# A change to a kernel

A Trainium2 kernel in raw Bass. Each change is traced through the code before it is run; then its result is given, and at the end why.

## The inputs

From the reference program:

~~~python
D_MODEL = 1024
BATCH = 1
SEQ = 512
DEPTH = 2
HEAD_DIM = 64
N_GROUP_HEADS = 4
GROUP_WIDTH = N_GROUP_HEADS * HEAD_DIM
MIX_WIDTH = 4 * GROUP_WIDTH
MLA_Q_RANK = 256
MLA_KV_RANK = 128
MLA_NOPE = 64
MLA_ROPE = 32
MLA_V = 64
SWA_KV_HEADS = 2
SWA_WINDOW = 128
IDX_HEADS = 8
IDX_DIM = 32
DSA_TOPK = 256
FOX_HEADS = 4
D_FF = 4 * D_MODEL
ROPE_THETA = 10000.0
Q_BLOCK = 128
EPS = 1e-6
IN_SPLITS = (
    MLA_Q_RANK, MLA_KV_RANK, MLA_ROPE,
    GROUP_WIDTH, SWA_KV_HEADS * HEAD_DIM, SWA_KV_HEADS * HEAD_DIM,
    GROUP_WIDTH, GROUP_WIDTH, GROUP_WIDTH, IDX_HEADS * IDX_DIM, IDX_DIM, IDX_HEADS,
    GROUP_WIDTH, GROUP_WIDTH, GROUP_WIDTH, FOX_HEADS,
)
IN_WIDTH = sum(IN_SPLITS)
DEPTH_2 = 1
DN_HEADS = 8
DN_DK = 128
DN_DV = 128
DN_QK_WIDTH = DN_HEADS * DN_DK
DN_WIDTH = DN_HEADS * DN_DV
CONV_K = 4
CHUNK = 64
DIL_CONFIGS = ((128, 1), (512, 4), (2048, 16))
HEADS_PER_GROUP = 4
ATTN_HEADS = HEADS_PER_GROUP * len(DIL_CONFIGS)
ATTN_HEAD_DIM = 64
def setup_inputs(seed=0):
    out = dict(first_inputs(seed))
    for name, value in second_inputs(seed + 1).items():
        if name != "x":
            out[name + "_2"] = value
    return out
def setup_inputs(seed=0):
    import zlib
    import numpy as np
    out = dict(_drawn_inputs(seed))
    spreads = {}
    factors = {'mla_q_norm': 8.0,
     'mla_kv_norm': 5.834,
     'swa_sinks': 8.0,
     'fox_b_f': 2.816,
     'norm_w_2': 6.739,
     'ada_b_2': 7.878,
     'a_log_2': 2.984,
     'dn_norm_w_2': 8.0,
     'final_norm_w_2': 2.79}
    for name, (base, spread) in spreads.items():
        noise = np.random.default_rng([zlib.crc32(name.encode()), seed]).standard_normal(out[name].shape)
        drawn = base * np.exp(spread * noise) if base else spread * noise
        out[name] = __import__('jax').numpy.asarray(drawn.astype(out[name].dtype))
    for name, factor in factors.items():
        out[name] = (out[name] * factor).astype(out[name].dtype)
    return out
~~~

## The kernel

This version passes the check below. Parts that the changes do not touch are left out, as marked.

~~~python
import itertools
from contextlib import ExitStack, contextmanager
import numpy as np
import concourse.bass as bass
from concourse import mybir
F32 = mybir.dt.float32
F32R = mybir.dt.float32r
BF16 = mybir.dt.bfloat16
ACT = mybir.ActivationFunctionType
ALU = mybir.AluOpType
AX_X = mybir.AxisListType.X
P = 128
S = 512
D = 1024
T = S // P
# ... lines 16 to 55 left out
        self.split = ctx.enter_context(nc.semaphore("weights_split"))
# ... lines 57 to 111 left out
def stage(nc, names):
    with ExitStack() as ctx:
        sems = [ctx.enter_context(nc.semaphore(n)) for n in names.split()]
        yield sems
        clear(nc, sems)
# ... lines 117 to 124 left out
def spread(ap, axis, n):
    ap = ap.unsqueeze(axis)
    shape = list(ap.shape)
    shape[axis] = n
    return ap.broadcast_to(shape)
Q_NORM, KV_NORM, PER_LAYER = 0, 2, 4
def opening(nc, sb, psum, weights, x, operand, small, a):
    ident = sb("ident", [P, P])
# ... lines 133 to 263 left out
    def __init__(self, psum, x, weights, ident, eps, small, work, operand, sems, again=None):
        self.SLOTS = work.shape[1] - 1
        self.psum, self.x, self.weights, self.ident, self.eps = psum, x, weights, ident, eps
        self.rows, self.gain, self.operand = work[:, 0:self.SLOTS, :], work[:, self.SLOTS, :], operand
# ... lines 268 to 331 left out
    def turn(self, pe, t):
        pe.wait_ge(self.scaled, t + 1)
        if t >= 2:
            pe.wait_ge(self.high_rows, 2 * (t - 1))
            pe.wait_ge(self.low_rows, 2 * (t - 1))
        for b in range(2):
            for k in range(4):
                mm = pe.transpose(self.bank(t, b)[:, k, :], self.rows[:, t % self.SLOTS, (4 * b + k) * P:(4 * b + k + 1) * P],
                                  self.ident[:])
            mm.then_inc(self.turned, 1)
# ... lines 342 to 365 left out
    def products(self, pe, start, lhs, chunks, per_half, written=None, freed=None, between=None):
        psum, weights = self.psum, self.weights
# ... lines 368 to 400 left out
    def add(self, dve, c, t, end, gate=None):
# ... lines 402 to 465 left out
def attention(nc, psum, jobs, stores, ident, ident_half, probs, probs_t, o_rows, stats, sems, besides=None):
    (scored, found, shifted, powered, turned, copied_act, copied_dve, valued, normed, flipped, stored, stored_low,
     dve_own, act_own, besides_done) = sems
# ... lines 469 to 472 left out
    TB, OUT = 4, 6
# ... lines 474 to 639 left out
def product_by_tokens(pe, psum, bank, weights, lhs, n_items, chunks, written=None, k=0):
    for i in range(n_items):
        w = weights.take(pe)
        for kk in range(w[0].shape[1]):
# ... lines 644 to 657 left out
        for h, bank in enumerate(banks):
# ... lines 659 to 724 left out
def layers(nc, psum, x, operand, weights, consts, vectors, plans, small, besides_last, a):
    ident, ones, causal, (ident_half, causal_half, window), gate_forms, eps = consts
    all_gains, all_sinks, all_forget_bias = vectors
    table_rows = nc.inline_tensor(tables(), name="position_tables")
    for l, (_, n_out, n_down) in enumerate(plans):
        lay = ExitStack()
        def sb(name, shape, ctx=lay, dtype=F32):
            return ctx.enter_context(nc.sbuf_tensor(f"{name}_{l}", shape, dtype))
# ... lines 733 to 806 left out
        self.psum, self.weights, self.turned_x, self.hidden, self.n, self.start = psum, weights, turned_x, hidden, n, start
# ... lines 808 to 849 left out
def half_mlp(nc, psum, x, weights, turned_x, hidden, n, work, per_half, beside=None):
# ... lines 851 to 889 left out
def final_half_mlp(nc, psum, x, weights, operand, hidden, n, work, per_half, ident, eps, small, gain_row, beside=None):
# ... lines 891 to 977 left out
    for i, (size, step) in enumerate(((64, 1), (32, 2))):
# ... lines 979 to 989 left out
    for kind, which in FRONT:
# ... lines 991 to 1000 left out
FRONT_ORDER = (
# ... lines 1002 to 1008 left out
    base = weights.taken
    order = FRONT_ORDER
# ... lines 1011 to 1255 left out
            def dense():
                for kind, which, i, last, slot, d in steps():
                    weights.low(dve, base + d)
                    if kind == "tokens" and which == "C" and last:
                        dve.wait_ge(weights.items_done, base + d + 1)
                        for t in range(T // 2, T):
                            dve.tensor_copy(values[:, t, 264:V_MLA], psum[:, 4 + t, 0:V_MLA - 264]).then_inc(stored_dve, 1)
                    yield
            def rope():
                def turn(i, tile, bank):
                    x, tmp = turned[:, tile, :], gate_work[:, i, :]
                    dve.wait_ge(permuted, i + 1)
                    own(dve.tensor_tensor(tmp, psum[:, bank, :], sin_32, ALU.mult))
                    own(dve.tensor_tensor(x, x, cos_32, ALU.mult))
                    dve.tensor_tensor(x, x, tmp, ALU.add).then_inc(roped_dve, 1)
# ... lines 1271 to 1378 left out
def select_keys(chosen, kept, best):
    per_tile = 2 * TOP_K // 8 + 1
    def step(dve, i):
# ... lines 1382 to 1389 left out
def layer_jobs(turned, values, gates, chosen, causal, window, sinks):
    jobs = []
    for group in JOB_ORDER:
        for pair in range(2):
            for t, h in itertools.product(range(T), (2 * pair, 2 * pair + 1)):
                r = 64 * (h % 2)
                w = (t + 1) * P
                q, k0, blocks = slice(t * P, w), 0, list(range(t + 1))
# ... lines 1398 to 1405 left out
                elif group == "b":
                    blocks = list(range(max(t - 1, 0), t + 1))
# ... lines 1408 to 1432 left out
H = 8
# ... lines 1434 to 1464 left out
def conv_projection(nc, psum, weights, turned_x, parts, rows, conv_cols, pick, head_vecs, work, end, keep):
    before, squares, soft = work
# ... lines 1467 to 1469 left out
    NB, SQ, BETA, DECAY = 4, 7, 5, 6
# ... lines 1471 to 1559 left out
def normalize_and_spread(nc, psum, parts, rows, ident, k_tok, v_tok, tok_cols, last_decay, work,
                         row_stats):
    SQ = 7
    norms, = row_stats
    exps, lasts, restart, split = work
# ... lines 1565 to 1567 left out
    with stage(nc, "dve_own q_done root_ready spread_done scaled k_turned stored_act stored_dve rows_exp lasts_ready "
# ... lines 1569 to 1587 left out
        def _(dve):
# ... lines 1589 to 1597 left out
            def part(ap, a):
                return ap.rearrange("p (n a c) -> p n a c", a=2, c=half)[:, :, a, :]
            first, second = lasts[:, 0:2 * T:2], lasts[:, 1:2 * T:2]
# ... lines 1601 to 1654 left out
def woven(order, **programs):
    for name in order:
        if name in programs:
            next(programs[name], None)
    for program in programs.values():
# ... lines 1660 to 1690 stand in the diff
    order = delta_order()
    def heads(ap):
        return ap.rearrange("p (h c) -> p h c", h=HG)
    def column(hh):
# ... lines 1695 to 1757 stand in the diff
                sp.dma_start(spilled[c], staging[:, c % SLOTS, :]).then_inc(spilled_slot[c % SLOTS], 16)
            def dense():
                for p in range(pairs):
                    for m in range(KD):
                        if m % (KD // 2) == 0:
                            weights.send(sp, start + 2 * p + 2 * m // KD + 1)
                        if m == 3 and p:
                            spill(2 * p - 1)
                        if m == KD - 1:
# ... lines 1767 to 1773 stand in the diff
        def _(pe):
            def form():
# ... lines 1776 to 1809 stand in the diff
                            c = slice(at + hh * P, at + (hh + 1) * P)
                            mm = pe.matmul(psum[:, 0, column(hh)], lms[lv][:, column(hh)], x_m[:, c], start=True, stop=True)
                        mm.then_inc(y_done, 1)
                        yield
                        pe.wait_ge(y_copied, j + 1)
                        if lv:
                            pe.wait_ge(refined, j)
                        for hh in range(HG):
# ... lines 1818 to 1820 left out
                            mm = pe.matmul(psum[:, 2, column(hh)], y[:, column(hh)], x_t[:, c], start=True, stop=True)
                        mm.then_inc(z_done, 1)
                        yield
# ... lines 1824 to 1830 stand in the diff
                        mm = pe.matmul(psum[:, 1, column(hh)], scaled_k[:, column(hh)], x_t[:, c], start=True, stop=True)
                    mm.then_inc(solved, 1)
                    yield
            def scan():
                def read(i):
                    t, g = i // G, i % G
                    tile = slice(t * P, (t + 1) * P)
                    pe.wait_ge(stored, i + 1)
                    pe.wait_ge(q_decayed, i + 1)
# ... lines 1840 to 1846 stand in the diff
                        pe.matmul(psum[:, OUT, column(hh)], q_t[:, HG * g + hh, tile], state[:, HG * g + hh, :],
                                  start=(hh == 0), stop=False, skip_group_check=True)
                def products_of(i):
                    t, g = i // G, i % G
                    if t:
                        pe.wait_ge(u_ready, i - 1)
                    else:
# ... lines 1854 to 1867 stand in the diff
                        hc = slice(h * P, (h + 1) * P)
                        if t < T - 1:
                            mm = pe.matmul(psum[:, ADDED, column(hh)], k_tok[:, t, hc], v_tok[:, t, hc], start=True,
                                           stop=True)
                    mm.then_inc(products, 1)
# ... lines 1873 to 1878 left out
            def dense():
                for p in range(pairs):
                    for i in range(2):
                        w = weights.take(pe)
                        for h in range(2):
                            if i == 0 and p:
                                pe.wait_ge(evicted, 2 * (p - 1) + h + 1)
                            for kk in range(KD // 2):
# ... lines 1887 to 1889 left out
                                if kk == KD // 2 - 1:
                                    if h:
                                        weights.used(mm)
                                    elif i:
                                        mm.then_inc(chunk_done, 1)
# ... lines 1895 to 1897 left out
        @block.scalar
        def _(act):
# ... lines 1900 to 1926 stand in the diff
                    for lv in range(2):
                        act.wait_ge(y_done, 2 * i + lv + 1)
                        for hh in range(HG):
                            h = HG * g + hh
                            copy = act.activation(y[:, column(hh)], psum[:, 0, column(hh)], ACT.Copy,
                                                  scale=tok_cols[:, 0, t, h:h + 1])
                        copy.then_inc(y_copied, 1)
# ... lines 1934 to 1942 stand in the diff
                    t, g = i // G, i % G
                    yield
                    act.wait_ge(products, i + 1)
                    act.activation(v_tok[:, t, HG * g * P:HG * (g + 1) * P], psum[:, OUT, :],
                                   ACT.Copy).then_inc(o_stored, 1)
                    yield
            def evict(c):
                if c >= SLOTS:
                    act.wait_ge(spilled_slot[c % SLOTS], 16 * (c // SLOTS))
                act.activation(staging[:, c % SLOTS, :], psum[:, DENSE + c % 2, :], ACT.Copy).then_inc(evicted, 1)
            def dense():
                for p in range(pairs):
                    for m in range(KD):
                        if m % (KD // 2) == 0:
                            weights.high(act, start + 2 * p + 2 * m // KD)
                        if m == 1 and p:
                            act.wait_ge(weights.items_done, start + 2 * p)
                            evict(2 * p - 1)
                        if m == 3 * KD // 4:
                            act.wait_ge(chunk_done, p + 1)
                            evict(2 * p)
# ... lines 1964 to 2018 stand in the diff
                    for lv in range(2):
                        yield
                        dve.wait_ge(z_done, 2 * i + lv + 1)
                        if lv == 0:
# ... lines 2023 to 2028 stand in the diff
                    t, g = i // G, i % G
                    c = slice(HG * P * g, HG * P * (g + 1))
                    if t:
                        dve.wait_ge(read_state, i - 1)
                        dve.tensor_tensor(v_tok[:, t, c], v_tok[:, t, c], psum[:, READ, :], ALU.subtract).then_inc(u_ready, 1)
                    yield
                    dve.wait_ge(products, i + 1)
                    for hh in range(HG):
# ... lines 2037 to 2040 left out
                        if t:
                            dve.scalar_tensor_tensor(out=state[:, h, :], in0=state[:, h, :],
                                                     scalar=last_decay[:, h, t:t + 1], in1=added, op0=ALU.mult,
                                                     op1=ALU.add).then_inc(state_ready, 1)
# ... lines 2045 to 2047 left out
            def dense():
                for p in range(pairs):
                    for m in range(KD):
                        if m % (KD // 2) == 0:
                            weights.low(dve, start + 2 * p + 2 * m // KD)
                        yield
            woven(order, form=form(), base=base(), level=level(), scan=scan(), dense=dense())
        @block.gpsimd
        def _(pool):
            def decay_queries(i):
                t, g = i // G, i % G
                hs = slice(HG * g, HG * (g + 1))
                tile = slice(t * P, (t + 1) * P)
                pool.wait_ge(exp_ready, i + 1)
                pool.tensor_tensor(q_t[:, hs, tile], q_t[:, hs, tile], heads(eg), ALU.mult).then_inc(q_decayed, 1)
            def operands(i):
# ... lines 2064 to 2094 stand in the diff
    end = start + n
    act_before = [sum(1 for e in epilogues[:c] if e[0] == "act") for c in range(n + 1)]
    dve_before = [c - act_before[c] for c in range(n + 1)]
# ... lines 2098 to 2141 left out
def second_items(w_in, w_proj_a, w_proj_b, w_out):
    one = lambda w: w.rearrange("o r c -> (o r) c")
    win, wa, wb, wout = (one(w) for w in (w_in, w_proj_a, w_proj_b, w_out))
    KB = wb.shape[0] // P
# ... lines 2146 to 2153 left out
def second_part(nc, psum, x, turned_x, weights, consts, vectors, masks, plan, small, out, a):
    ident, ones, causal, (ident_half, causal_half, window), gate_forms, eps = consts
    cols, conv_cols, head_vecs, gate_row, silu_c = vectors
    decay_mask, level_masks, pick, window_incl_half, residues_half = masks
    _, n_conv, n_out, KB = plan
    n_conv += weights.taken
    with ExitStack() as all2:
        def sb(name, shape, ctx=all2, dtype=F32):
            return ctx.enter_context(nc.sbuf_tensor(name, shape, dtype))
        qk = sb("qk", [P, 2 * H, S])
        v_tok = sb("v_tok", [P, T, D])
        x_kept = nc.dram_tensor("x_kept", [P, T, D], F32, kind="Internal")
        spilled = nc.dram_tensor("spilled", [2 * H + KB, P, S], F32, kind="Internal")
# ... lines 2167 to 2174 stand in the diff
                v_t = sb("v_t", [P, H, S], ctx)
                with ExitStack() as c2:
                    conv_projection(nc, psum, weights, turned_x, (q_t, k_t, v_t), heads_rows, conv_cols, pick, head_vecs,
                                    (sb("before", [P, 3, S + 3], c2), scratch, sb("soft", [H, 2, S], c2)), n_conv,
                                    (x, x_kept))
                k_tok = sb("k_tok", [P, T, D], ctx)
                normalize_and_spread(nc, psum, (q_t, k_t, v_t), heads_rows, ident, k_tok, v_tok, tok_cols,
                                     last_decay, (x[0:H, 0, :].rearrange("p (a s) -> p a s", a=2),
# ... lines 2183 to 2202 stand in the diff
            q = sb("q_dilated", [P, KB, S], ctx)
            stats = sb("stats_2", [P, 5, 2 * GROUPS * 2 * T], ctx)
            y = x[:].rearrange("p t d -> p (t d)").rearrange("p (c s) -> p c s", s=S)[:, 0:KB, :]
# ... lines 2206 to 2223 left out
PROJECT_ORDER = ("dense dense gated dense gated dense gated dense gated dense gated dense gated dense gated dense gated dense gated "
                 "dense gated dense dense gated dense dense dense dense dense dense").split()
def projected_and_gated(nc, psum, weights, operand, o_tok, z, y_pair, gate_a, junk, spilled, cols, ident, o_stats, v_t, q, k, v, C):
    base = weights.taken
    pairs = 3 * C // 2
    N_STATS = T * H
    order = PROJECT_ORDER
# ... lines 2231 to 2240 left out
            def dense():
                for d in range(2 * pairs):
                    weights.send(sp, base + d + 1)
                    if d == 12:
                        sp.wait_ge(turned, H)
                        sp.dma_start(gate_a, spilled[H:2 * H].rearrange("c p s -> p c s")).then_inc(gate_landed, 16)
                    yield
# ... lines 2248 to 2252 left out
            def dense():
                for p in range(pairs):
                    if p >= 2:
                        pe.wait_ge(stored, 2 * (p - 1))
                    for i in range(2):
                        w = weights.take(pe)
                        for h in range(2):
                            for kk in range(KD // 2):
                                kc = i * (KD // 2) + kk
                                mm = product(pe, psum[:, 2 * (p % 2) + h, :], [w[j][:, kk, h * P:(h + 1) * P] for j in (0, 1)],
                                             [operand[:, kc, j, :] for j in (0, 1)], start=(kc == 0), stop=(kc == KD - 1))
                        weights.used(mm)
                        yield
# ... lines 2266 to 2344 left out
            def dense():
                for d in range(2 * pairs):
                    weights.low(dve, base + d)
                    yield
# ... lines 2349 to 2373 left out
def dilated_attention(nc, psum, q, k, v, y, stats, C, window_incl, causal, residues, ident, ident_half, sb):
    jobs = []
    for g in range(GROUPS):
        for pair in range(2):
            for b, i in itertools.product(range(T), (2 * pair, 2 * pair + 1)):
                c = 2 * g + i // 2
                r = 64 * (i % 2)
                blocks = [b] if g else list(range(max(b - 1, 0), b + 1))
# ... lines 2382 to 2392 left out
GATE_ORDER = "dense merge dense merge dense merge dense merge dense merge dense merge dense merge dense".split()
def gate_and_merge_weights(nc, psum, weights, operand, gate_b, z, spilled_z, y, y_pair, stats, lse, top, pair, ident, C):
    base = weights.taken
    order = GATE_ORDER
# ... lines 2397 to 2449 left out
            def dense():
                for p in range(KD // 2):
                    for i in range(2):
                        weights.high(act, base + 2 * p + i)
                        if i:
                            act.wait_ge(weights.items_done, base + 2 * p + 2)
                            for h in range(2):
                                act.activation(gate_b[:, 2 * p + h, :], psum[:, 2 * (p % 2) + h, :],
                                               ACT.Sigmoid).then_inc(stored, 1)
                        yield
# ... lines 2460 to 2480 left out
            def dense():
                for d in range(KD):
                    weights.low(dve, base + d)
                    yield
# ... lines 2485 to 2569 left out
def program(nc, a, out):
    with ExitStack() as ctx:
        def sb(name, shape, dtype=F32, ctx=ctx):
            return ctx.enter_context(nc.sbuf_tensor(name, shape, dtype))
        psum = ctx.enter_context(nc.psum_tensor("psum", [P, 8, 512], F32))
# ... lines 2575 to 2582 left out
        masks = (sb("decay_mask", [P, P]), sb("level_masks", [P, len(LEVELS), P]), sb("pick", [P, 31]),
                 sb("window_incl_half", [P, 2 * P], BF16),
                 sb("residues_half", [P, P], BF16))
# ... lines 2586 to 2615 left out
~~~

## The check

Each version is built for the chip and then run in the instruction-level simulator with its race detector on. The run must end, and the outputs must be finite and agree with the reference within bounds. A version can fail by a data race, a semaphore race, a deadlock, NaN or inf, wrong values, a read of memory that it has not written, or a refusal by the build. The simulator fills memory that was never written with NaN and refuses most reads of bytes that still belong to an earlier tile. The race detector takes semaphore waits and drains, with what follows from them, as order. Queue order serves between TensorE's matmuls and transposes, except in the row-tile case below; on another engine it does not order a compute instruction's write after an earlier compute instruction's read, whatever the distance. It also counts as data races, when nothing orders them, two engines on one PSUM bank and 32-partition quadrant, reads included; two matmuls from different row tiles of one tiling mode into one bank and quadrant; and two Pool instructions in which different Q7 cores both read or both write the same 16 partitions, the cores being counted from each operand's start partition. A wait on an engine's compute instruction covers its earlier compute instructions. Most reads of SBUF or PSUM bytes last written under another tensor's name are refused, padding included.

## Change 1, to the kernel above

~~~diff
--- before.py
+++ after.py
@@ -1660,31 +1660,29 @@
         for _ in program:
             pass
 SIZE = 32
-PROBLEMS = H * P // SIZE
+BLOCKS = S // SIZE
 PIVOTS = SIZE - 1
+G_UNITS = 2 * T
 def delta_order():
-    two = ["base", "base", "dense"]
-    lead = ("form dense form dense dense out dense dense dense".split() + two * 5 + ["form"] + two + two + ["form", "out"]
-            + two * 8 + ["base", "back", "dense", "dense"])
-    unit = ("level base base dense level dense base level base base dense level dense base level base base base "
-            "dense").split()
-    period = unit + unit + "read base base dense read base base products base dense products base dense".split()
-    follow = two + two + "base base base back form dense form dense out dense".split()
-    names = {"read": "scan", "products": "scan"}
-    order = list(lead)
+    order = []
     for t in range(T):
-        order += [s for s in period if s != "base" or t + 1 < T]
-        if t + 1 < T:
-            order += [s for s in follow if s not in ("form", "out") or t + 2 < T]
-    return [names.get(s, s) for s in order]
+        order += "form dense form dense".split()
+        if t:
+            order += ["out"]
+    order += "form dense out dense dense dense dense".split()
+    order += "base base dense base dense".split() * 10 + "base turn back".split() + ["dense"] * 7
+    for i in range(G_UNITS):
+        order += ("level scan dense level dense scan level dense dense level dense level dense reload").split()
+    return order
 def delta(nc, psum, weights, turned_x, spilled, staging, q_t, k_t, k_tok, v_tok, rows, tok_cols, last_decay,
           decay_mask, level_masks, ident, work, scratch, n_dense):
-    lt, attn, x_m, x_t, y, eg, lms, state, blocks, inverse, inverse_t, outer, beta = work
-    beta_rows, block_rows, image_m, image_t = scratch
-    dec, vb = y, eg
+    lt, x_m, x_t, y, eg, lms, state, blocks, inverse, outer, beta = work
+    beta_rows, block_rows, inverse_out, inverse_t_out = scratch
+    decs, vb, inverse_t = (y, lms[1]), eg, blocks
     G, HG = 2, 4
     N = T * G
     NH = H
+    NB = P // SIZE
     READ, OUT, ADDED, DENSE, SLOTS = 3, 4, 5, 6, 3
     start = weights.taken
     pairs = n_dense // 2
@@ -1695,63 +1693,69 @@
         return slice(hh * P, (hh + 1) * P)
     def diagonal(ap, b):
         return ap.rearrange("p (h c) -> p h c", c=P)[b * SIZE:(b + 1) * SIZE, :, b * SIZE:(b + 1) * SIZE]
-    def of_image(image, b):
-        return image[b * SIZE:(b + 1) * SIZE].rearrange("r h c -> h r c")[:, :, b * SIZE:(b + 1) * SIZE]
+    def slot(i):
+        return lt[:, i * HG * P:(i + 1) * HG * P]
+    def attn(i):
+        t, g = i // G, i % G
+        return k_t[:, HG * g:HG * (g + 1), t * P:(t + 1) * P]
     def matrix(ap):
         return ap.rearrange("p (r c) -> p r c", r=SIZE)
     def updated(i):
         return HG * min(i, G * (T - 1))
-    with stage(nc, "blank beta_out beta_in formed argued decayed exp_ready lower_ready attn_ready q_decayed blocks_out "
-                   "blocks_in inverted inverse_turned images_out images_in level_ready y_done y_copied z_done x_refined "
+    with stage(nc, "beta_out beta_in formed argued decayed exp_ready lower_ready attn_ready q_decayed blocks_out "
+                   "blocks_in inverted inverse_turned inverse_stored images_0 images_1 level_ready y_done y_copied z_done x_refined "
                    "refined v_ready k_ready k_decayed solved stored dve_own read_state u_ready products o_stored "
-                   "state_ready chunk_done evicted spilled_0 spilled_1 spilled_2") as (
-            blank, beta_out, beta_in, formed, argued, decayed, exp_ready, lower_ready, attn_ready, q_decayed, blocks_out,
-            blocks_in, inverted, inverse_turned, images_out, images_in, level_ready, y_done, y_copied, z_done, x_refined,
-            refined, v_ready, k_ready, k_decayed, solved, stored, dve_own, read_state, u_ready, products, o_stored,
-            state_ready, chunk_done, evicted, spilled_0, spilled_1, spilled_2), nc.Block() as block:
+                   "state_ready cleared chunk_done evicted spilled_0 spilled_1 spilled_2") as (
+            beta_out, beta_in, formed, argued, decayed, exp_ready, lower_ready, attn_ready, q_decayed, blocks_out,
+            blocks_in, inverted, inverse_turned, inverse_stored, images_0, images_1, level_ready, y_done, y_copied, z_done,
+            x_refined, refined, v_ready, k_ready, k_decayed, solved, stored, dve_own, read_state, u_ready, products, o_stored,
+            state_ready, cleared, chunk_done, evicted, spilled_0, spilled_1, spilled_2), nc.Block() as block:
         spilled_slot = (spilled_0, spilled_1, spilled_2)
-        NB = P // SIZE
+        images_in = (images_0, images_1)
         @block.sync
         def _(sp):
             def out():
                 for t in range(T):
                     if t == 0:
-                        sp.dma_start(beta_rows[:], rows[:, 0, :]).then_inc(beta_out, 16)
-                        sp.wait_ge(blank, 2)
-                        sp.dma_start(image_m.rearrange("r h c -> r (h c)"), x_m).then_inc(images_out, 16)
-                        sp.dma_start(image_t.rearrange("r h c -> r (h c)"), x_t).then_inc(images_out, 16)
-                        sp.wait_ge(beta_out, 16)
-                        for b in range(NB):
-                            sp.dma_start(beta[b * NH:(b + 1) * NH], beta_rows.rearrange(
-                                "h (t b i) -> b h t i", t=T, b=NB)[b]).then_inc(beta_in, 16)
-                    else:
-                        sp.wait_ge(blocks_in, 16 * t)
+                        sp.dma_start(beta_rows.rearrange("n h i -> h n i"),
+                                     rows[:, 0, :].rearrange("h (n i) -> h n i", i=SIZE)).then_inc(beta_out, 16)
                     sp.wait_ge(lower_ready, G * (t + 1))
                     for b in range(NB):
-                        sp.dma_start(block_rows[b].rearrange("h j i -> j h i"),
-                                     diagonal(lt[:, (t % 2) * NH * P:(t % 2 + 1) * NH * P], b)).then_inc(blocks_out, 16)
+                        sp.dma_start(block_rows[NB * t + b].rearrange("h j i -> j h i"),
+                                     diagonal(lt[:, t * NH * P:(t + 1) * NH * P], b)).then_inc(blocks_out, 16)
+                    if t == 0:
+                        sp.wait_ge(beta_out, 16)
+                        sp.dma_start(beta, beta_rows.rearrange("n h i -> (n h) i")).then_inc(beta_in, 16)
                     sp.wait_ge(blocks_out, 16 * NB * (t + 1))
-                    if t:
-                        sp.wait_ge(inverted, t)
-                    sp.dma_start(blocks, block_rows.rearrange("b h j i -> (b h) (j i)")).then_inc(blocks_in, 16)
-                    yield
+                    part = slice(t * NB * NH, (t + 1) * NB * NH)
+                    sp.dma_start(blocks[part], block_rows.rearrange("n h j i -> (n h) (j i)")[part]).then_inc(blocks_in, 16)
+                    yield
+            def load(i):
+                t, g = i // G, i % G
+                for b in range(NB):
+                    for image, source in ((x_m, inverse_out), (x_t, inverse_t_out)):
+                        sp.dma_start(diagonal(image[:, g * HG * P:(g + 1) * HG * P], b),
+                                     source[NB * t + b, HG * g:HG * (g + 1)].rearrange("h r c -> r h c")
+                                     ).then_inc(images_in[g], 16)
             def back():
-                for t in range(T):
-                    sp.wait_ge(inverted, t + 1)
-                    if t == 0:
-                        sp.wait_ge(images_out, 32)
-                    else:
-                        sp.wait_ge(images_in, 32 * t)
-                    for b in range(NB):
-                        sp.dma_start(of_image(image_m, b), matrix(inverse)[b * NH:(b + 1) * NH]).then_inc(images_out, 16)
-                    sp.wait_ge(inverse_turned, t + 1)
-                    for b in range(NB):
-                        sp.dma_start(of_image(image_t, b), matrix(inverse_t)[b * NH:(b + 1) * NH]).then_inc(images_out, 16)
-                    sp.wait_ge(images_out, 32 + 2 * 16 * NB * (t + 1))
-                    sp.wait_ge(solved, G * t)
-                    sp.wait_ge(refined, 2 * G * t)
-                    sp.dma_start(x_m, image_m.rearrange("r h c -> r (h c)")).then_inc(images_in, 16)
-                    sp.dma_start(x_t, image_t.rearrange("r h c -> r (h c)")).then_inc(images_in, 16)
+                first, rest = slice(0, NB * NH), slice(NB * NH, BLOCKS * NH)
+                sp.wait_ge(inverted, 1)
+                for part in (first, rest):
+                    sp.dma_start(inverse_out.rearrange("n h r c -> (n h) (r c)")[part], inverse[part]
+                                 ).then_inc(inverse_stored, 16)
+                sp.wait_ge(inverse_turned, 1)
+                for part in (first, rest):
+                    sp.dma_start(inverse_t_out.rearrange("n h r c -> (n h) (r c)")[part], inverse_t[part]
+                                 ).then_inc(inverse_stored, 16)
+                sp.wait_ge(inverse_stored, 64)
+                sp.wait_ge(cleared, 2)
+                for g in range(G):
+                    load(g)
+                yield
+            def reload():
+                for i in range(G, N):
+                    sp.wait_ge(cleared, 2 * (i - 1) + 2)
+                    load(i)
                     yield
             def spill(c):
                 sp.wait_ge(evicted, c + 1)
@@ -1767,7 +1771,7 @@
                             spill(2 * p)
                         yield
                 spill(2 * pairs - 1)
-            woven(order, out=out(), back=back(), dense=dense())
+            woven(order, out=out(), back=back(), reload=reload(), dense=dense())
             for s in range(SLOTS):
                 sp.wait_ge(spilled_slot[s], 16 * len(range(s, n_dense, SLOTS)))
         @block.tensor
@@ -1776,34 +1780,34 @@
                 for i in range(N):
                     t, g = i // G, i % G
                     tile = slice(t * P, (t + 1) * P)
-                    if i:
-                        pe.wait_ge(attn_ready, i)
-                        pe.wait_ge(exp_ready, i)
-                    if t >= 2 and g == 0:
-                        pe.wait_ge(stored, G * (t - 1))
+                    bank = 3 * (i % 2)
+                    if i >= 2:
+                        pe.wait_ge(attn_ready, i - 1)
+                        pe.wait_ge(exp_ready, i - 1)
                     for hh in range(HG):
                         h = HG * g + hh
-                        pe.matmul(psum[:, 0, column(hh)], ident[0:NH, h:h + 1].broadcast_to([NH, P]), rows[:, 1, tile],
+                        pe.matmul(psum[:, bank, column(hh)], ident[0:NH, h:h + 1].broadcast_to([NH, P]), rows[:, 1, tile],
                                   start=True, stop=True)
                     for hh in range(HG):
                         h = HG * g + hh
-                        pe.matmul(psum[:, 1, column(hh)], k_t[:, h, tile], k_t[:, h, tile], start=True, stop=True)
-                        mm = pe.matmul(psum[:, 2, column(hh)], k_t[:, h, tile], q_t[:, h, tile], start=True, stop=True)
+                        pe.matmul(psum[:, bank + 1, column(hh)], k_t[:, h, tile], k_t[:, h, tile], start=True, stop=True)
+                        mm = pe.matmul(psum[:, bank + 2, column(hh)], k_t[:, h, tile], q_t[:, h, tile], start=True, stop=True)
                     mm.then_inc(formed, 1)
                     yield
             def level():
                 for i in range(N):
                     t, g = i // G, i % G
-                    formed_before = G * min(t + 2, T)
                     at = NH * P // G * g
                     for lv in range(2):
                         j = 2 * i + lv
                         pe.wait_ge(level_ready, j + 1)
                         if lv == 0:
-                            pe.wait_ge(images_in, 32 * (t + 1))
-                            pe.wait_ge(attn_ready, formed_before)
-                            pe.wait_ge(exp_ready, formed_before)
-                            pe.wait_ge(stored, i)
+                            pe.wait_ge(images_in[g], 2 * NB * 16 * (t + 1))
+                            if i == 0:
+                                pe.wait_ge(attn_ready, N)
+                                pe.wait_ge(exp_ready, N)
+                            else:
+                                pe.wait_ge(stored, i)
                         else:
                             pe.wait_ge(x_refined, i + 1)
                         for hh in range(HG):
@@ -1824,7 +1828,7 @@
                     pe.wait_ge(refined, 2 * (i + 1))
                     pe.wait_ge(v_ready, i + 1)
                     pe.wait_ge(k_ready, i + 1)
-                    scaled_k = lt[:, (i % 4) * HG * P:(i % 4 + 1) * HG * P]
+                    scaled_k = slot(i)
                     for hh in range(HG):
                         c = slice(at + hh * P, at + (hh + 1) * P)
                         pe.matmul(psum[:, 0, column(hh)], x_t[:, c], vb[:, column(hh)], start=True, stop=True)
@@ -1840,7 +1844,7 @@
                     pe.wait_ge(o_stored, i)
                     pe.wait_ge(state_ready, updated(i - 1))
                     for hh in range(HG):
-                        mm = pe.matmul(psum[:, READ, column(hh)], k_t[:, HG * g + hh, tile], state[:, HG * g + hh, :],
+                        mm = pe.matmul(psum[:, READ, column(hh)], slot(i)[:, column(hh)], state[:, HG * g + hh, :],
                                        start=True, stop=True)
                     mm.then_inc(read_state, 1)
                     for hh in range(HG):
@@ -1854,14 +1858,12 @@
                         pe.wait_ge(stored, i + 1)
                         if i:
                             pe.wait_ge(o_stored, i)
-                    pe.wait_ge(attn_ready, i + 1)
                     pe.wait_ge(k_decayed, i + 1)
                     pe.wait_ge(state_ready, updated(i))
                     for hh in range(HG):
                         h = HG * g + hh
                         hc = slice(h * P, (h + 1) * P)
-                        at = (i % 4) * HG * P + hh * P
-                        mm = pe.matmul(psum[:, OUT, column(hh)], attn[:, at:at + P], v_tok[:, t, hc], start=(t == 0),
+                        mm = pe.matmul(psum[:, OUT, column(hh)], attn(i)[:, hh, :], v_tok[:, t, hc], start=(t == 0),
                                        stop=True, skip_group_check=True)
                     for hh in range(HG):
                         h = HG * g + hh
@@ -1900,27 +1902,22 @@
             def form():
                 for i in range(N):
                     t, g = i // G, i % G
+                    bank, dec = 3 * (i % 2), decs[i % 2]
+                    act.wait_ge(argued, i + 1)
+                    act.activation(dec, dec, ACT.Exp).then_inc(decayed, 1)
                     if i:
                         act.wait_ge(q_decayed, i)
-                    act.wait_ge(argued, i + 1)
-                    act.activation(dec, dec, ACT.Exp).then_inc(decayed, 1)
-                    act.activation(heads(eg)[:, :, 0:P // 2], heads(psum[:, 0, :])[:, :, 0:P // 2], ACT.Exp)
+                    act.activation(heads(eg)[:, :, 0:P // 2], heads(psum[:, bank, :])[:, :, 0:P // 2], ACT.Exp)
                     for hh in range(HG):
                         part = slice(hh * P + P // 2, (hh + 1) * P)
-                        growth = act.activation(eg[:, part], psum[:, 0, part], ACT.Exp,
+                        growth = act.activation(eg[:, part], psum[:, bank, part], ACT.Exp,
                                                 bias=last_decay[:, HG * g + hh, T + t:T + t + 1])
                     growth.then_inc(exp_ready, 1)
                     yield
-            def base():
-                for t in range(T):
-                    for step in range(PIVOTS):
-                        if step == PIVOTS - 1:
-                            act.wait_ge(inverted, t + 1)
-                            if t:
-                                act.wait_ge(images_out, 32 + 2 * 16 * NB * t)
-                            act.activation(matrix(inverse_t), matrix(inverse).rearrange("p r c -> p c r"),
-                                           ACT.Copy).then_inc(inverse_turned, 1)
-                        yield
+            def turn():
+                act.wait_ge(inverted, 1)
+                act.activation(matrix(inverse_t), matrix(inverse).rearrange("p r c -> p c r"), ACT.Copy).then_inc(inverse_turned, 1)
+                yield
             def level():
                 for i in range(N):
                     t, g = i // G, i % G
@@ -1934,9 +1931,8 @@
                         yield
                         yield
                     act.wait_ge(solved, i + 1)
-                    tile = slice(t * P, (t + 1) * P)
                     act.activation(v_tok[:, t, HG * g * P:HG * (g + 1) * P], psum[:, 0, :], ACT.Copy)
-                    act.activation(k_t[:, HG * g:HG * (g + 1), tile], heads(psum[:, 1, :]), ACT.Copy).then_inc(stored, 1)
+                    act.activation(slot(i), psum[:, 1, :], ACT.Copy).then_inc(stored, 1)
                     yield
             def scan():
                 for i in range(N):
@@ -1964,55 +1960,54 @@
                         yield
                 act.wait_ge(weights.items_done, start + 2 * pairs)
                 evict(2 * pairs - 1)
-            woven(order, form=form(), base=base(), level=level(), scan=scan(), dense=dense())
+            woven(order, form=form(), turn=turn(), level=level(), scan=scan(), dense=dense())
         @block.vector
         def _(dve):
             own = Chain(dve, dve_own)
-            dve.memset(x_m, 0.0).then_inc(blank, 1)
-            dve.memset(x_t, 0.0).then_inc(blank, 1)
+            dve.memset(x_m, 0.0).then_inc(cleared, 1)
+            dve.memset(x_t, 0.0).then_inc(cleared, 1)
             def form():
-                for i in range(N):
-                    t, g = i // G, i % G
-                    slot = slice((i % 4) * HG * P, (i % 4 + 1) * HG * P)
-                    dve.wait_ge(formed, i + 1)
-                    for hh in range(HG):
-                        h = HG * g + hh
-                        for a, col in ((0, 1), (1, 4)):
-                            part = slice(hh * P + a * P // 2, hh * P + (a + 1) * P // 2)
-                            arg = dve.scalar_tensor_tensor(out=dec[:, part], in0=psum[:, 0, part],
-                                                           scalar=tok_cols[:, col, t, h:h + 1],
-                                                           in1=decay_mask[:, a * P // 2:(a + 1) * P // 2],
-                                                           op0=ALU.subtract, op1=ALU.add)
-                    arg.then_inc(argued, 1)
-                    dve.wait_ge(decayed, i + 1)
-                    dve.tensor_tensor(lt[:, slot], psum[:, 1, :], dec, ALU.mult).then_inc(lower_ready, 1)
-                    dve.tensor_tensor(attn[:, slot], psum[:, 2, :], dec, ALU.mult).then_inc(attn_ready, 1)
+                for i in range(N + 1):
+                    if i < N:
+                        t, g = i // G, i % G
+                        bank, dec = 3 * (i % 2), decs[i % 2]
+                        dve.wait_ge(formed, i + 1)
+                        if i >= 2:
+                            dve.wait_ge(attn_ready, i - 1)
+                        for hh in range(HG):
+                            h = HG * g + hh
+                            for a, col in ((0, 1), (1, 4)):
+                                part = slice(hh * P + a * P // 2, hh * P + (a + 1) * P // 2)
+                                arg = dve.scalar_tensor_tensor(out=dec[:, part], in0=psum[:, bank, part],
+                                                               scalar=tok_cols[:, col, t, h:h + 1],
+                                                               in1=decay_mask[:, a * P // 2:(a + 1) * P // 2],
+                                                               op0=ALU.subtract, op1=ALU.add)
+                        arg.then_inc(argued, 1)
+                    if i:
+                        bank, dec = 3 * ((i - 1) % 2), decs[(i - 1) % 2]
+                        dve.wait_ge(decayed, i)
+                        dve.tensor_tensor(slot(i - 1), psum[:, bank + 1, :], dec, ALU.mult).then_inc(lower_ready, 1)
+                        dve.tensor_tensor(attn(i - 1), heads(psum[:, bank + 2, :]), heads(dec), ALU.mult).then_inc(attn_ready, 1)
                     yield
             def base():
                 l, x = matrix(blocks), matrix(inverse)
-                for t in range(T):
-                    for j in range(PIVOTS):
-                        if j == 0:
-                            if t == 0:
-                                dve.wait_ge(beta_in, 16 * NB)
-                            else:
-                                dve.wait_ge(images_out, 32 + 2 * 16 * NB * t)
-                                dve.wait_ge(inverse_turned, t)
-                            own(dve.memset(inverse, 0.0))
-                            own(dve.memset(inverse[:, 0:SIZE * SIZE:SIZE + 1], 1.0))
-                            dve.wait_ge(blocks_in, 16 * (t + 1))
-                            own(dve.tensor_tensor(l, l, spread(beta[:, t, :], 1, SIZE), ALU.mult))
-                        below, left = SIZE - 1 - j, j + 1
-                        part = outer[:, 0:below * left].rearrange("p (r c) -> p r c", r=below)
-                        own(dve.tensor_tensor(part, spread(l[:, j, j + 1:SIZE], 2, left),
-                                              spread(x[:, j, 0:left], 1, below), ALU.mult))
-                        step_done = dve.tensor_tensor(x[:, j + 1:SIZE, 0:left], x[:, j + 1:SIZE, 0:left], part,
-                                                      ALU.subtract)
-                        if j < PIVOTS - 1:
-                            own(step_done)
-                        else:
-                            step_done.then_inc(inverted, 1)
-                        yield
+                own(dve.memset(inverse, 0.0))
+                own(dve.memset(inverse[:, 0:SIZE * SIZE:SIZE + 1], 1.0))
+                dve.wait_ge(beta_in, 16)
+                dve.wait_ge(blocks_in, 16 * T)
+                own(dve.tensor_tensor(l, l, spread(beta, 1, SIZE), ALU.mult))
+                for j in range(PIVOTS):
+                    below, left = SIZE - 1 - j, j + 1
+                    part = outer[:, 0:below * left].rearrange("p (r c) -> p r c", r=below)
+                    own(dve.tensor_tensor(part, spread(l[:, j, j + 1:SIZE], 2, left),
+                                          spread(x[:, j, 0:left], 1, below), ALU.mult))
+                    step_done = dve.tensor_tensor(x[:, j + 1:SIZE, 0:left], x[:, j + 1:SIZE, 0:left], part,
+                                                  ALU.subtract)
+                    if j < PIVOTS - 1:
+                        own(step_done)
+                    else:
+                        step_done.then_inc(inverted, 1)
+                    yield
             def level():
                 for i in range(N):
                     at = slice(HG * P * (i % G), HG * P * (i % G + 1))
@@ -2023,6 +2018,10 @@
                             dve.tensor_tensor(x_m[:, at], x_m[:, at], psum[:, 1, :], ALU.subtract).then_inc(x_refined, 1)
                         dve.tensor_tensor(x_t[:, at], x_t[:, at], psum[:, 2, :], ALU.subtract).then_inc(refined, 1)
                         yield
+                    if i + G < N:
+                        dve.wait_ge(solved, i + 1)
+                        dve.memset(x_m[:, at], 0.0).then_inc(cleared, 1)
+                        dve.memset(x_t[:, at], 0.0).then_inc(cleared, 1)
                     yield
             def scan():
                 for i in range(N):
@@ -2064,31 +2063,28 @@
                 t, g = i // G, i % G
                 hs = slice(HG * g, HG * (g + 1))
                 part = slice(HG * g * P, HG * (g + 1) * P)
-                slot = lt[:, (i % 4) * HG * P:(i % 4 + 1) * HG * P]
-                pool.wait_ge(lower_ready, i + 1)
-                if i:
+                if i == 0:
+                    pool.wait_ge(attn_ready, N)
+                    pool.wait_ge(q_decayed, N)
+                else:
                     pool.wait_ge(y_done, 2 * i)
                 for lv in range(2):
-                    pool.tensor_tensor(heads(lms[lv]), heads(slot), spread(level_masks[:, lv, :], 1, HG),
+                    pool.tensor_tensor(heads(lms[lv]), heads(slot(i)), spread(level_masks[:, lv, :], 1, HG),
                                        ALU.mult).then_inc(level_ready, 1)
                 if i:
                     pool.wait_ge(solved, i)
-                pool.wait_ge(q_decayed, G * min(i // G + 2, T))
                 pool.tensor_tensor(heads(vb), heads(v_tok[:, t, part]), spread(tok_cols[:, 0, t, hs], 2, P),
                                    ALU.mult).then_inc(v_ready, 1)
                 pool.wait_ge(blocks_out, 16 * NB * (t + 1))
                 pool.wait_ge(level_ready, 2 * (i + 1))
                 kk = heads(k_tok[:, t, part])
-                pool.tensor_tensor(heads(slot), kk, spread(tok_cols[:, 2, t, hs], 2, P), ALU.mult).then_inc(k_ready, 1)
+                pool.tensor_tensor(heads(slot(i)), kk, spread(tok_cols[:, 2, t, hs], 2, P), ALU.mult).then_inc(k_ready, 1)
                 pool.wait_ge(k_ready, i + 1)
                 pool.tensor_tensor(kk, kk, spread(tok_cols[:, 3, t, hs], 2, P), ALU.mult).then_inc(k_decayed, 1)
-            for t in range(T):
-                for tt in ((0, 1) if t == 0 else (t + 1,)):
-                    if tt < T:
-                        for g in range(G):
-                            decay_queries(G * tt + g)
-                for g in range(G):
-                    operands(G * t + g)
+            for i in range(N):
+                decay_queries(i)
+            for i in range(N):
+                operands(i)
 def channel_products(nc, psum, weights, pair, chunks, epilogues, loads=None):
     n = len(epilogues)
     start = weights.taken
@@ -2167,8 +2163,7 @@
         q_t, k_t = qk[:, 0:H, :], qk[:, H:2 * H, :]
         scratch = v_tok[:].rearrange("p t d -> p (t d)").rearrange("p (k s) -> p k s", k=H)
         with ExitStack() as conv:
-            shared_rows = sb("heads_rows", [PROBLEMS + SIZE, 2, S], conv)
-            heads_rows = shared_rows[0:H]
+            heads_rows = sb("heads_rows", [H, 2, S], conv)
             tok_cols = sb("tok_cols", [P, 5, T, H], conv)
             last_decay = sb("last_decay", [P, H, 2 * T], conv)
             with ExitStack() as ctx:
@@ -2183,20 +2178,17 @@
                                                   x[0:H, 2, 0:4 * T], x[0:H, 1, 0:S], x[0:H, 1, S:2 * S]),
                                      (x[0:16, 3, :].rearrange("p (a s) -> p a s", a=2),))
                 flat_x, flat_v = (b[:].rearrange("p a c -> p (a c)") for b in (x, v_t))
-                work = (flat_x[:, 0:2048], flat_x[:, 2048:4096], sb("inverse_rows", [P, D], ctx)[:],
+                work = (flat_x, sb("inverse_rows", [P, D], ctx)[:],
                         sb("inverse_cols", [P, D], ctx)[:], flat_v[:, 2560:3072], flat_v[:, 3072:3584],
                         (flat_v[:, 3584:4096], sb("lower_64", [P, 512], ctx)[:]),
                         flat_v[:, 1536:2560].rearrange("p (h c) -> p h c", h=H),
-                        sb("blocks", [PROBLEMS + SIZE, SIZE * SIZE], ctx)[SIZE:],
-                        sb("block_inverse", [PROBLEMS + SIZE, SIZE * SIZE], ctx)[SIZE:],
-                        shared_rows[SIZE:].rearrange("p a s -> p (a s)"), sb("outer", [PROBLEMS + SIZE, 256], ctx)[SIZE:],
-                        sb("block_beta", [PROBLEMS + SIZE, T, SIZE], ctx)[SIZE:])
+                        sb("blocks", [P, SIZE * SIZE], ctx)[:], sb("block_inverse", [P, SIZE * SIZE], ctx)[:],
+                        sb("outer", [P, 256], ctx)[:], sb("block_beta", [P, SIZE], ctx)[:])
                 delta(nc, psum, weights, turned_x, spilled, v_t[:, 0:3, :], q_t, k_t, k_tok, v_tok, heads_rows, tok_cols,
                       last_decay, decay_mask, level_masks, ident, work,
-                      (nc.dram_tensor("beta_rows", [H, S], F32, kind="Internal"),
-                       nc.dram_tensor("block_rows", [P // SIZE, H, SIZE, SIZE], F32, kind="Internal"),
-                       nc.dram_tensor("image_m", [P, H, P], F32, kind="Internal"),
-                       nc.dram_tensor("image_t", [P, H, P], F32, kind="Internal")), 2 * H + KB)
+                      tuple(nc.dram_tensor(name, shape, F32, kind="Internal") for name, shape in (
+                          ("beta_rows", [BLOCKS, H, SIZE]), ("block_rows", [BLOCKS, H, SIZE, SIZE]),
+                          ("inverse_out", [BLOCKS, H, SIZE, SIZE]), ("inverse_t_out", [BLOCKS, H, SIZE, SIZE]))), 2 * H + KB)
         merged = scratch
         with ExitStack() as ctx:
             y_pair = sb("y_pair", [P, KD, 2, S], ctx, F32R)
~~~

### Trace

1. The hunks, in order.
 - `delta_order` is rewritten. It now has 9 `form`, 4 `out`, 31 `base`, one `turn`, one `back`, then eight units of `level scan dense level dense scan level dense dense level dense level dense reload`.
 - `work` and `scratch` are regrouped: `lt` is the whole of `flat_x`, `decs = (y, lms[1])`, `inverse_t = blocks`, and the `attn` buffer is gone.
 - `slot(i)` and `attn(i)` are helpers, the latter a view of `k_t`.
 - Semaphores: `blank`, `images_out` and `images_in` go; `inverse_stored`, `images_0`, `images_1` and `cleared` come.
 - Sync: `out`, `load`, `back` and `reload`.
 - PE: form alternates banks 0-2 and 3-5; the level waits change; scan reads `slot(i)` and `attn(i)`.
 - ACT: form, `turn`, and the store into `slot(i)`.
 - DVE: form lags by one, there is a single base pass, and memsets follow each unit.
 - Pool: all `decay_queries`, then all `operands`.
 - Allocation: `blocks`, `block_inverse`, `outer` and `block_beta` are on 128 partitions; four DRAM tensors change shape.

2. Order counts. `dense`: 8 + 5 + 20 + 7 + 8*6 = 88. The printed configuration gives 12 heads * 64 / 128 = 6 for KB, if `wb` has that many rows; then `n_dense` is 22 and pairs 11, and with KD = 8 there are 88 steps, which agrees. `form` is 9 against `range(N + 1)` on DVE. `base` is 20 + 10 + 1 = 31 = PIVOTS. `level` is 5 per unit, matching PE (2+2+1 yields), ACT (2+2+1) and DVE (2+2+1). `scan` is 2 per unit, 16 in all.

3. Do form's banks collide? Unit 0 uses 0, 1, 2; unit 1 uses 3, 4, 5; unit 2 returns to 0-2 after `attn_ready >= 1` and `exp_ready >= 1`, which cover unit 0's readers. ACT reads bank `3*(i%2)` after `argued >= i+1`, when DVE's reads of it are over. Unit 7 waits for 6, covering unit 5. Level's first write to bank 0 waits for `attn_ready` and `exp_ready` of 8. These are ordered.

4. `dec` reuse: DVE writes `decs[0]` for i = 2 after `attn_ready >= 1`, past its own reads, and `decayed` has been awaited. Pool writes `lms[1]` only after `attn_ready >= 8`. `eg` is rewritten by ACT after `q_decayed >= i`, and Pool reuses it as `vb` after `q_decayed >= 8`. No open access remains here.

5. `attn(i)` over `k_t`: unit i alone reads heads 4g..4g+3 at tile t in form, and `decayed >= i+1` implies `formed >= i+1`. The later state read now takes `slot(i)`, which ACT fills at `stored`. `slot(7)` ends at 4096, the width of `flat_x`. Pool overwrites `slot(i)` only after `blocks_out` and `level_ready`.

6. Sync DMAs. `blocks[part]` for t = 0 is partitions 0..31 and for t = 3 is 96..127; `blocks_in` reaches 64 and DVE waits for `16 * T` = 64. `beta` is 16*8 = 128 partitions by 32. `inverse_stored` gets four DMAs, 64. Each `load` makes 8 DMAs, 128 counts, and PE waits for `128*(t+1)` on its own g. `cleared`: 2 at first, unit 0 brings it to 4, and reload for i = 2 waits for 2*1+2 = 4; i = 7 waits for 14 = 2 + 2*6. `inverse_t` overwrites `blocks` after `inverted`, past DVE's last read.

7. The early phase across queues. Sync's first `out` follows four forms; it waits for `lower_ready >= 2`, and DVE's lagging form has given 3 by then. The fourth `out` waits for 8 and follows the ninth form. `back` follows 31 `base` steps on DVE and `turn` on ACT. This phase advances.

8. Now the units, and where scan stands in them. The old period ran both units, ten `level` steps, and only then the four scan steps. The new unit puts its first scan after level step 1 and its second after level step 2, already in unit 0. Does any engine's scan generator lag by a unit to allow this? On ACT the printed body is `yield`, `act.wait_ge(products, i + 1)`, the store with `o_stored`, `yield`. For i = 0 the first `next` stops at the first yield, and the second `next` emits `act.wait_ge(products, 1)`. No empty unit precedes it.

9. ACT's queue for unit 0, by hand: level step 1 waits for `y_done >= 1` and copies y; scan step 1 is empty; level step 2 is empty; scan step 2 waits for `products >= 1`; level step 3 waits for `y_done >= 2`; level step 5 waits for `solved >= 1` and increments `stored`. So ACT's first `stored` sits behind `products >= 1`.

10. Who raises `products`? Only `mm.then_inc(products, 1)` in PE's `products_of(i)`. For i = 0, t is 0, so the else branch emits `pe.wait_ge(stored, i + 1)`, i.e. `stored >= 1`. The only increment of `stored` is ACT's `act.activation(slot(i), psum[:, 1, :], ACT.Copy).then_inc(stored, 1)`, later in ACT's queue. Thus ACT waits for PE's product while PE's product waits for ACT's store.

11. Could the omitted lines of PE's scan loop (1873 to 1878) break the cycle? They decide only when PE issues `products_of(0)`; wherever that is, its own printed wait needs `stored >= 1`. An early call also holds PE before `solved`, a late one leaves ACT held. The cycle does not need those lines.

12. DVE confirms it apart from ACT. Its scan for i = 0 has no read part, yields, and then emits `dve.wait_ge(products, 1)` at the second scan step. Level step 4, with `z_done >= 2` and the second `refined`, comes after. PE's solve waits for `refined >= 2`, and `stored` waits for `solved`. This is a second cycle through the same `products`. The drain loop in `woven` only appends what is left, so it moves nothing ahead of these waits.

13. Remaining places. The names in the semaphore string and the tuple agree in order. `work` has 11 entries for 11 names. `outer` needs at most 16*16 = 256. Pool has no PSUM operand, DMAs touch SBUF and DRAM only, and `diagonal` keeps partitions in dim 0, as the SBUF page of the Trainium skill demands. No refusal by the build is in sight, and no race was found before unit 0's second scan.

14. Weighing: the early phase is ordered by counts that check out. At unit 0, ACT stops at `products >= 1` with `stored` behind it, on every schedule, since the engines in question run strict FIFO queues. The forecast is a hang in the first level unit, before any output is compared.

Verdict before the run: it deadlocks (chance of passing: 3 in 100).

### Result

The version deadlocked.

~~~text
DeadlockException: Deadlock detected!
simulate(): machine quiescent with 25 timeline(s) still parked — deadlock:
  core 0 I-14727: parked on SemWait { wait: SyncWait { sync_type: semaphore, id: 105, ant_name: Some("weights_split"), wait_mode: sem_ge_imm, wait_value: Some(235), wait_reg: None }, receive_overhead_ns: 0 }
  core 0 I-15230: parked on SemWait { wait: SyncWait { sync_type: semaphore, id: 122, ant_name: Some("stored"), wait_mode: sem_ge_imm, wait_value: Some(1), wait_reg: None }, receive_overhead_ns: 12 }
  core 0 I-16105: parked on SemWait { wait: SyncWait { sync_type: semaphore, id: 126, ant_name: Some("products"), wait_mode: sem_ge_imm, wait_value: Some(1), wait_reg: None }, receive_overhead_ns: 8 }
  core 0 I-16549: parked on SemWait { wait: SyncWait { sync_type: semaphore, id: 126, ant_name: Some("products"), wait_mode: sem_ge_imm, wait_value: Some(1), wait_reg: None }, receive_overhead_ns: 7 }
[cut]
~~~

## Trying a fix

Steps 9, 10 and 12 found it: the two parks on `products` >= 1 are the printed scan waits of ACT and DVE, the one on `stored` >= 1 is PE's `products_of(0)`. The message is cut and names no engines. Scan must trail level by one unit.

~~~diff
--- before.py
+++ after.py
@@ -1672,6 +1672,8 @@
     order += "form dense out dense dense dense dense".split()
     order += "base base dense base dense".split() * 10 + "base turn back".split() + ["dense"] * 7
+    unit = "level scan dense level dense scan level dense dense level dense level dense reload".split()
     for i in range(G_UNITS):
-        order += ("level scan dense level dense scan level dense dense level dense level dense reload").split()
+        order += [s for s in unit if i or s != "scan"]
+    order += ["scan"] * 2
     return order
 def delta(nc, psum, weights, turned_x, spilled, staging, q_t, k_t, k_tok, v_tok, rows, tok_cols, last_decay,
~~~

Unit i now carries scan i-1, whose `stored` wait of i is already met by the preceding level unit; the last two scan steps follow unit 7. Scan keeps 16 steps and dense 88. Scan uses banks 3 to 5, level 0 to 2, and reuse remains behind `o_stored`, `u_ready` and `state_ready`. The remaining risk is a race or wrong value in the rewritten units that the deadlock hid, or the left-out PE loop; passing is more likely than not. Chance of passing: 80 in 100.

The patched version passed the check.

The pass confirms that trailing scan by one unit cures the fault, in the simulator and not on a chip. Scan i-1 still runs between level steps of unit i; only the last scan has no level work beside it. "PE's `products_of(0)`" rests on left-out lines 1873 to 1878: `read(0)`, if called, holds the same wait. The other hunks were not tested alone. "Scan must trail level by one unit" is stronger than needed: the order before the change ran the scan steps of both units of a period right after their `level` steps, and it passed.

## Why change 1 failed

A queue held at a wait does not reach the increment behind it, so whatever an engine waits for must be obtainable without what stands later in its own queue. Before the change, a period ran ten `level` steps before its four scan steps, which protected these lines. ACT is strict FIFO in the Trainium skill's PSUM page, so a chip would hang too (not run).

The trace in hindsight. Steps 8 to 10 decided it, and step 12 found the separate DVE cycle. These counts recompute: 88 dense, 31 base, 9 form, 16 scan, and `cleared` at 14 for i = 7. Step 1 is wrong that memsets follow each unit: by `if i + G < N` units 6 and 7 have none, as the count in step 6 needs. Step 1 is also loose on the four DRAM tensors: `beta_rows` and `block_rows` change shape, while `image_m` and `image_t` are replaced by `inverse_out` and `inverse_t_out`. Step 11 touched left-out lines but showed that the cycle holds wherever `products_of(0)` is issued. Step 2 took the number of rows of `wb` from the configuration, and said so. The patched version's pass supports, in the simulator, the closures of steps 3 to 6 on banks, `attn(i)` and `cleared`.

To carry over. When a change reorders work on in-order engine queues, expand the order, the first and last units included, and check on each engine that what a wait needs can be reached without any instruction behind that wait in the same queue.
